# Hybrid layer: gated convolution, gated recurrence, cross-attention and normalisations

A Trainium2 kernel in raw Bass, and a series of changes to it. Each change is traced through the code, then its result is given.

The kernel walks the input projection in 8 pairs of 24 weight units, then runs the output projection, the attention heads and a last projection. SP loads each unit into a ring of 4 `raw` slots, ScalarE rounds it into `w_hi`, VectorE writes the remainder into `w_lo`, and PE multiplies both into the PSUM tensor `acc`. Within a pair, VectorE and ScalarE also run the convolutions, the gates and the recurrence, while Pool loads gate weights and the columns of `memb`. Several SBUF tiles share bytes through nested allocation scopes. All order between engines comes from counted semaphores such as `units_used`, `acc_freed`, `gates_done` and `mem_landed`.

## The inputs

The reference program's inputs, by name, type and shape:

~~~text
x: float32 [1, 256, 2048]
mem: float32 [1, 256, 2048]
norm_mix_g: float32 [1, 2048]
w_in: float32 [1, 2048, 12288]
conv_a_w: float32 [1, 3, 2048]
conv_a_b: float32 [1, 2048]
conv_b_w: float32 [1, 4, 2048]
conv_b_b: float32 [1, 2048]
w_rgate: float32 [1, 16, 128, 128]
b_rgate: float32 [1, 2048]
w_igate: float32 [1, 16, 128, 128]
b_igate: float32 [1, 2048]
lru_lambda: float32 [1, 2048]
w_out: float32 [1, 4096, 2048]
norm_x_g: float32 [1, 2048]
norm_mem_g: float32 [1, 2048]
w_q: float32 [1, 2048, 2048]
w_kv: float32 [1, 2048, 4096]
w_o: float32 [1, 2048, 2048]
norm_f_g: float32 [2048]
~~~

## The kernel

This version passes the check below. Parts that the changes do not touch are left out, as marked.

~~~python
from contextlib import ExitStack
import numpy as np
import concourse.bass as bass
from concourse import mybir
from concourse.alu_op_type import AluOpType as ALU
F32 = mybir.dt.float32
F32R = mybir.dt.float32r
ACT = mybir.ActivationFunctionType
AX_X = mybir.AxisListType.X
P = 128
EPS = 1e-6
LRU_C = 8.0
HEADS = 4
def hybrid_layer(nc, x, mem, norm_mix_g, w_in, conv_a_w, conv_a_b, conv_b_w, conv_b_b,
                 w_rgate, b_rgate, w_igate, b_igate, lru_lambda, w_out,
                 norm_x_g, norm_mem_g, w_q, w_kv, w_o, norm_f_g, out):
    S, D = x.shape[1], x.shape[2]
    M = mem.shape[1]
    assert x.shape[0] == 1 and M == S and S == 2 * P
    TT = S // P
    KD = D // P
    KM = w_out.shape[1] // P
    UW = 1024
    PW = 256
    PK = UW // PW
    PU = KD // PK
    MW = 512
    MK = UW // MW
    MT = PW // P
    RING = 4
    HD = D // HEADS
    HC = HD // P
    SCORE_SCALE = float(HD) ** -0.5
    PAIRS = D // PW
    NG = D // MW
    KINDS = (4, 5, 0, 2, 1, 3)
    U_PAIR = len(KINDS) * PU
    U_OUT = PAIRS * U_PAIR
    U_GO = KM // MK
    U_K0 = U_OUT + NG * U_GO
    U_KH = (HD // PW) * PU
    U_V = KD // MK
    U_HEAD = U_KH + U_V + U_KH
    U_ATT = U_K0 + U_KH
    U_LAST = U_ATT + (HEADS - 1) * U_HEAD
    U_WO = U_LAST + U_KH + U_V
    U_END = U_WO + NG * U_V
# ... lines 48 to 53 left out
    with ExitStack() as ctx:
        def sb(name, shape, dt=F32, stack=ctx):
            return stack.enter_context(nc.sbuf_tensor(name, shape, dt))
        def sem(name):
            return ctx.enter_context(nc.semaphore(name))
# ... lines 59 to 69 left out
        TURNS_BEFORE = (range(0, 8), range(8, 12), range(12, 16), ())
        WEIGH_LAST = 2
        UNITS_AMID = (3, 7, 11, 15)
        SOFTPLUS_AMID = 7
        H_TURNS = (range(0, 2), range(2, 4), range(4, 6), range(6, 8), range(8, 11), range(11, 14), range(14, 16), ())
# ... lines 75 to 77 left out
        VN = {n: KD * k for k, n in enumerate(
            ["mix_g", "x_g", "mem_g", "aw0", "aw1", "aw2", "ab", "bw0", "bw1", "bw2", "bw3", "bb", "br", "bi", "lam"])}
        VN["decay"] = VN["lam"] + KD
        def v_(name, m):
            return vflat[:, VN[name] + m:VN[name] + m + 1] if isinstance(m, int) else vflat[:, bass.ds(m + VN[name], 1)]
# ... lines 83 to 91 left out
        acc = ctx.enter_context(nc.psum_tensor("acc", [P, 2, 2, 512], F32))
        aux = ctx.enter_context(nc.psum_tensor("aux", [P, 4, 512], F32))
# ... lines 94 to 99 left out
        table_early = sem("table_early")
        ident_zero, ident_ready = sem("ident_zero"), sem("ident_ready")
        vrows_landed, vec_turned, vec_ready = sem("vrows_landed"), sem("vec_turned"), sem("vec_ready")
        softplus_act, softplus_pool, softplus_dve = sem("softplus_act"), sem("softplus_pool"), sem("softplus_dve")
        decay_ready = sem("decay_ready")
        x_landed = [[sem(f"x_landed{t}{c}") for c in range(2)] for t in range(TT)]
        x_scaled_pool = sem("x_scaled_pool")
        x_stat, x_scaled = sem("x_stat"), [sem(f"x_scaled{t}") for t in range(TT)]
        turn_done, turn_hi, turn_lo = sem("turn_done"), sem("turn_hi"), sem("turn_lo")
        pads_zero = sem("pads_zero")
        half_ready = sem("half_ready")
        gate_w_landed, gates_done = sem("gate_w_landed"), sem("gates_done")
        xc_hi_ready, xc_lo_ready, gw_hi_ready, gw_lo_ready = (sem("xc_hi_ready"), sem("xc_lo_ready"),
                                                              sem("gw_hi_ready"), sem("gw_lo_ready"))
        conv_b_step, gb_sig = sem("conv_b_step"), sem("gb_sig")
        gate_sig, tanh_ready = sem("gate_sig"), sem("tanh_ready")
        d1_ready, d_ready, s_ready, q_ready, a_ready = (sem("one_plus_t"), sem("d_ready"), sem("s_ready"),
                                                       sem("q_ready"), sem("a_ready"))
        mult_ready, mult_first, ixc_ready, u_ready = sem("mult_ready"), sem("mult_first"), sem("ixc_ready"), sem("u_ready")
        scanned, gb_silu, yb_ready, yb_hi, yb_lo = sem("scanned"), sem("gb_silu"), sem("yb_ready"), sem("yb_hi"), sem("yb_lo")
        cv_ready, conv_a_step, ba_conv, ga_sig = sem("cv_ready"), sem("conv_a_step"), sem("ba_conv"), sem("ga_sig")
        ga_silu, ya_ready, ya_hi, ya_lo = sem("ga_silu"), sem("ya_ready"), sem("ya_hi"), sem("ya_lo")
        mem_landed, mem_squared, mem_stat, mem_staged = (sem("mem_landed"), sem("mem_squared"), sem("mem_stat"),
                                                         sem("mem_staged"))
        h_squared, h_stat = sem("h_squared"), sem("h_stat")
        scores_done, score_max, exp_done, exp_scale = sem("scores_done"), sem("score_max"), sem("exp_done"), sem("exp_scale")
        kq_hi, kq_lo = sem("kq_hi"), sem("kq_lo")
        p_turned, pt_hi, pt_lo, v_hi_ready = sem("p_turned"), sem("pt_hi"), sem("pt_lo"), sem("v_hi_ready")
        pv_done, o_hi, o_lo = sem("pv_done"), sem("o_hi"), sem("o_lo")
        fg_landed, o_squared, f_stat = sem("fg_landed"), sem("o_squared"), sem("f_stat")
        first_tile, h_last, gained, out_dve, out_act, stored = (sem("first_tile"), sem("h_last"), sem("gained"),
                                                                sem("out_dve"), sem("out_act"), sem("stored"))
        with ExitStack() as with_mem:
            memb = sb("memb", [P, TT, D], stack=with_mem)
            with ExitStack() as first:
                xn = sb("xn", [P, TT, D], stack=first)
                sp = sb("sp", [P, 8, KD], stack=first)
                junk = sb("junk", [P, 2, D // 2], stack=first)
            with ExitStack() as mixer:
                def tile(name, pad=0, stack=mixer, dt=F32):
                    return sb(name, [P, MT, S + pad], dt, stack)
                half = tile("half")
                xb = tile("xb", 3)
                cv = tile("cv", 2)
                xc, g_pre = tile("xc"), tile("g_pre")
                with ExitStack() as after_gates:
                    g_sig, t2 = tile("g_sig", stack=after_gates), tile("t2", stack=after_gates)
                xc_hi, gw_hi = tile("xc_hi", dt=F32R), sb("gw_hi", [P, 2, MT, P], F32R, mixer)
                ig = tile("ig")
                with ExitStack() as after_gates:
                    dd = tile("dd", stack=after_gates)
                xc_lo = tile("xc_lo", dt=F32R)
                ss, qq, aa = (tile(n) for n in ("ss", "qq", "aa"))
                with ExitStack() as after_gates:
                    va = tile("va", stack=after_gates)
                gw_lo = sb("gw_lo", [P, 2, MT, P], F32R, mixer)
                gw = sb("gw", [P, 2, MT, P], stack=mixer)
                ba, ca, conv_a = t2, dd, ss
            with ExitStack() as later:
                stage = sb("stage", [P, TT, MW], stack=later)
                junk_a = sb("junk_a", [P, MW], stack=later)
        k_lo = sb("k_lo", [P, HC, M], F32R)
        q_lo = sb("q_lo", [P, HC, S], F32R)
        v_lo = sb("v_lo", [P, TT, HD], F32R)
        pT_lo = sb("pT_lo", [P, TT, S], F32R)
        half_k = sb("half_k", [P, MT, S])
        assert HC * (M + S) + TT * (HD + S) + MT * S == TT * D
        k_hi = sb("k_hi", [P, HC, M], F32R)
# ... lines 168 to 175 left out
        def _(sp_):
# ... lines 177 to 189 left out
            def unit(i, per, c, w, k0, nk, base, col, width):
                first_column = base + col
                if not isinstance(base, int):
                    first_column = sp_.snap(first_column)
                sp_.wait_ge(raw_freed, i * per + c + 1)
                if not isinstance(base, int) and k0 == col == 0:
                    sp_.sem_inc(wait_carrier, 1)
                dst = raw[:, c % RING, :].rearrange("p (k n) -> p k n", k=nk)
                src = w[:, k0:k0 + nk, bass.ds(first_column, width)]
                sp_.dma_start(dst, src).then_inc(raw_landed[c % RING], 16)
# ... lines 200 to 207 left out
            def keys(i, per, u, base, col, w):
                for g in range(HD // PW):
                    for q in range(PU):
                        unit(i, per, u + g * PU + q, w, q * PK, PK, base, col + g * PW, PW)
            def values(i, per, u, base, col, w):
                for q in range(U_V):
                    unit(i, per, u + q, w, q * MK, MK, base, col, MW)
# ... lines 215 to 223 left out
            for t in range(TT):
                for c in range(NG):
                    sp_.wait_ge((out_dve, out_act)[c % 2], t * (NG // 2) + c // 2 + 1)
                    cols = slice(c * MW, (c + 1) * MW)
                    sp_.dma_start(outs[:, t, cols], h[:, t, cols]).then_inc(stored, 16)
            sp_.wait_ge(stored, 16 * TT * NG)
        @block.gpsimd
        def _(pool):
            pool.memset(ident[:], 0.0).then_inc(ident_zero, 1)
            pool.wait_ge(ident_zero, 1)
            pool.affine_select(out=ident[:], in_=ident[:], compare_op=ALU.not_equal, fill=1.0, base=0,
                               pattern=[[-1, P]], channel_multiplier=1).then_inc(ident_ready, 1)
            def chain(ins):
                steps[0] += 1
                ins.then_inc(softplus_pool, 1)
                pool.wait_ge(softplus_pool, steps[0])
            def gate_weights(head):
                heads = slice(head, head + MT) if isinstance(head, int) else bass.ds(head, MT)
                for k, w in enumerate((w_rgate, w_igate)):
                    pool.dma_start(gw[:, k], w[0, heads].rearrange("m i j -> i m j")).then_inc(gate_w_landed, 16)
            pool.wait_ge(x_stat, 8)
            for c in range(D // 2, D, MW):
                nc.gpsimd.tensor_scalar(xn[:, 1, c:c + MW], h[:, 1, c:c + MW], x_rs[:, 1:2], None,
# ... lines 247 to 250 left out
            steps = [0]
            pool.wait_ge(softplus_act, 2)
            chain(nc.gpsimd.tensor_scalar(den, z, 1.0, 2.0, ALU.mult, ALU.add))
            pool.wait_ge(softplus_dve, 1)
            chain(nc.gpsimd.tensor_tensor(r, z, inv, ALU.mult))
            chain(nc.gpsimd.tensor_tensor(r2, r, r, ALU.mult))
            chain(nc.gpsimd.tensor_scalar(poly, r2, 1.0 / 19, 1.0 / 17, ALU.mult, ALU.add))
            for k in range(15, 0, -2):
                chain(nc.gpsimd.tensor_tensor(poly, poly, r2, ALU.mult))
                chain(nc.gpsimd.tensor_scalar(poly, poly, 1.0, 1.0 / k, ALU.mult, ALU.add))
            chain(nc.gpsimd.tensor_tensor(poly, poly, r, ALU.mult))
            chain(nc.gpsimd.tensor_scalar(neg, lam, -1.0, 0.0, ALU.mult, ALU.max))
            chain(nc.gpsimd.tensor_scalar(neg, neg, LRU_C / 2, 0.0, ALU.mult, ALU.add))
            chain(nc.gpsimd.tensor_scalar(poly, poly, LRU_C, 0.0, ALU.mult, ALU.add))
            nc.gpsimd.tensor_tensor(vflat[:, VN["decay"]:VN["decay"] + KD], poly, neg, ALU.add).then_inc(decay_ready, 1)
            def mem_columns(i):
                cols = bass.ds(i * PW, PW)
                pool.dma_start(memb[:, :, cols], ms[:, :, cols]).then_inc(mem_landed, 16)
            pool.wait_ge(units_used, 2 * PU)
            mem_columns(0)
            with pool.Fori(1, PAIRS) as i:
                pool.wait_ge(gates_done, i)
                gate_weights(i * MT)
                pool.wait_ge(mem_squared, i * TT)
                mem_columns(i)
            pool.wait_ge(turn_lo, 3 * KD)
            pool.dma_start(fg[:], norm_f_g.rearrange("(o d) -> o d", o=1).to_broadcast([P, D])).then_inc(fg_landed, 16)
        @block.tensor
        def _(pe):
            def project_unit(i, per, c, src, a, q):
                s = c % RING
                pe.wait_ge(raw_freed, i * per + c + 1 + RING)
                for kk in range(PK):
                    kc = q * PK + kk
                    for m in range(MT):
                        wh = w_hi[:, s, kk * PW + m * P:kk * PW + (m + 1) * P]
                        wl = w_lo[:, s, kk * PW + m * P:kk * PW + (m + 1) * P]
                        both = (acc[:, a, m, :], wh, src[:, kc].rearrange("p a b -> p (a b)"))
                        high = (acc[:, a, m, 0:S], wl, src[:, kc, 0, :])
                        last = kc == KD - 1
                        for o, l, r in ((high, both) if last else (both, high)):
                            mm = nc.tensor.matmul(o, l, r, start=kc == 0 and l is wh, stop=last and l is wh)
                mm.then_inc(units_used, 1)
            def mix_unit(i, per, c, src, a, q, nk, tiles=range(TT)):
                s = c % RING
# ... lines 296 to 305 left out
                if TT - 1 in tiles:
                    mm.then_inc(units_used, 1)
                return mm
            def turn(src, c):
                for t in range(TT):
                    mm = nc.tensor.transpose(aux[:, c % 4, t * P:(t + 1) * P], src[:, t, c * P:(c + 1) * P], ident[:])
                mm.then_inc(turn_done, 1)
            pe.wait_ge(ident_ready, 1)
            pe.wait_ge(vrows_landed, 16 * 11)
            for k in range(2):
                rows_k = P if k == 0 else (15 * KD - P)
                mm = nc.tensor.transpose(aux[:, 0, k * P:k * P + rows_k], vrows[0:rows_k, k, :], ident[0:rows_k, 0:rows_k])
            mm.then_inc(vec_turned, 1)
            def pair(i, first):
                for g in range(len(KINDS)):
                    pe.wait_ge(acc_freed, i * len(KINDS) + g + 1)
                    for q in range(PU):
                        c = g * PU + q
                        if first and c == 0:
                            pe.wait_ge(vec_ready, 1)
                        for k in (TURNS_BEFORE[c] if first and c < PU else ()):
                            if k % 4 == 0:
                                pe.wait_ge(x_scaled[0], k // 4 + 1)
                                if k < KD // 2:
                                    pe.wait_ge(x_scaled[1], k // 4 + 1)
                                else:
                                    pe.wait_ge(x_scaled_pool, (k - KD // 2) // 4 + 1)
                            if k >= 4:
                                pe.wait_ge(turn_lo, k - 3)
                            turn(xn, k)
                        if first and c < PU:
                            pe.wait_ge(turn_lo, (c + 1) * PK)
                        project_unit(i, U_PAIR, c, xT, g % 2, q)
                        if c == 8:
                            pe.wait_ge(gw_lo_ready, i + 1)
                            pe.wait_ge(xc_lo_ready, i + 1)
                            for k in range(2):
                                for m in range(MT):
                                    o = aux[:, k, m * S:(m + 1) * S]
                                    nc.tensor.matmul(o, gw_hi[:, k, m, :], xc_hi[:, m, :], start=True, stop=False)
                                    nc.tensor.matmul(o, gw_hi[:, k, m, :], xc_lo[:, m, :], start=False, stop=False)
                                    mm = nc.tensor.matmul(o, gw_lo[:, k, m, :], xc_hi[:, m, :], start=False, stop=True)
                            mm.then_inc(gates_done, 1)
            pair(0, True)
            with pe.Fori(1, PAIRS) as i:
                pair(i, False)
            G0 = PAIRS * len(KINDS)
            with pe.Fori(0, NG // 2) as i:
                for s in range(2):
                    pe.wait_ge(acc_freed, i * 2 + G0 + s + 1)
                    for q in range(U_GO):
                        if s == 0 and q == KD // MK - 1:
                            pe.wait_ge(ya_lo, PAIRS)
                        if s == 0 and q == U_GO - 1:
                            pe.wait_ge(yb_lo, PAIRS)
                        mix_unit(i, 2 * U_GO, U_OUT + s * U_GO + q, yT, s, q, KM)
                        if 4 <= q < 8:
# ... lines 363 to 365 left out
                            for t in range(TT):
                                mm = nc.tensor.transpose(aux[:, q - 4, t * P:(t + 1) * P],
                                                         stage[:, t, (q - 4) * P:(q - 3) * P], ident[:])
                            mm.then_inc(turn_done, 1)
            G0 += NG
            pe.wait_ge(turn_lo, 2 * KD)
# ... lines 372 to 381 left out
            def scores(halves):
                pe.wait_ge(kq_lo, halves + 4)
                for t in range(TT):
                    tile_ = slice(t * P, (t + 1) * P)
                    for d in range(HC):
                        o = aux[:, 0, t * M:(t + 1) * M]
                        nc.tensor.matmul(o, q_hi[:, d, tile_], k_hi[:, d, :], start=d == 0, stop=False)
                        nc.tensor.matmul(o, q_hi[:, d, tile_], k_lo[:, d, :], start=False, stop=False)
                        mm = nc.tensor.matmul(o, q_lo[:, d, tile_], k_hi[:, d, :], start=False, stop=d == HC - 1)
                mm.then_inc(scores_done, 1)
            def turn_p(i):
                pe.wait_ge(exp_scale, i * 3 + 3)
                for mk in range(TT):
                    for t in range(TT):
                        mm = nc.tensor.transpose(aux[:, 1, mk * S + t * P:mk * S + (t + 1) * P],
                                                 pp[:, t, mk * P:(mk + 1) * P], ident[:])
                mm.then_inc(p_turned, 1)
            def weigh_values(i, groups):
                pe.wait_ge(pt_lo, i + 1)
                pe.wait_ge(acc_freed, groups + 5)
                for d in range(HC):
                    o = aux[:, 2 + d // 2, (d % 2) * S:(d % 2 + 1) * S]
                    for mk in range(TT):
                        vh, vl = (w[:, mk, d * P:(d + 1) * P] for w in (v_hi, v_lo))
                        nc.tensor.matmul(o, vh, pT_hi[:, mk, :], start=mk == 0, stop=False)
                        nc.tensor.matmul(o, vh, pT_lo[:, mk, :], start=False, stop=False)
                        mm = nc.tensor.matmul(o, vl, pT_hi[:, mk, :], start=False, stop=mk == TT - 1)
                mm.then_inc(pv_done, 1)
            def queries_values(i, per, u, groups, head):
                for g in range(2):
                    pe.wait_ge(acc_freed, groups + g + 1)
                    for q in range(PU):
                        project_unit(i, per, u + g * PU + q, hT, g, q)
                pe.wait_ge(acc_freed, groups + 3)
                for q in range(U_V):
                    mix_unit(i, per, u + U_KH + q, xT, 0, q, KD)
                    if q == 1:
                        scores(head * 4)
                    if q == 5:
                        turn_p(head)
# ... lines 422 to 434 left out
            for n in range(NG):
                pe.wait_ge(acc_freed, G0 + n + 1)
                for q in range(U_V):
                    if n == NG - 1 and q == U_V - RING:
                        for t in range(TT):
                            for k in range(q, U_V):
                                mm = mix_unit(0, 0, U_WO + n * U_V + k, oT, (n + 1) % 2, k, KD, [t])
                            if t == 0:
                                mm.then_inc(first_tile, 1)
                        break
                    if n == 0:
# ... lines 446 to 450 left out
        def _(act):
            def high(i, per, c):
                s = c % RING
                act.wait_ge(raw_landed[s], i * (per // RING * 16) + (c // RING + 1) * 16)
                if c >= RING:
                    act.wait_ge(units_used, i * per + c + 1 - RING)
                nc.scalar.activation(w_hi[:, s, :], raw[:, s, :], ACT.Copy).then_inc(hi_ready, 1)
            act.wait_ge(raw_freed, RING)
            nc.scalar.activation(start[:, 2:3], start[:, 0:1], ACT.Sqrt).then_inc(table_early, 1)
# ... lines 460 to 470 left out
            def turned_high(dst, gain, count, bank):
                act.wait_ge(turn_done, count)
                nc.scalar.activation(dst, aux[:, bank, 0:S], ACT.Copy, scale=gain).then_inc(turn_hi, 1)
            def softplus_exp():
                lam = vflat[:, VN["lam"]:VN["lam"] + KD]
                nc.scalar.activation(sp[:, 0, :], lam, ACT.Abs).then_inc(softplus_act, 1)
                act.wait_ge(softplus_act, 1)
                nc.scalar.activation(sp[:, 1, :], sp[:, 0, :], ACT.Exp, scale=-1.0).then_inc(softplus_act, 1)
# ... lines 479 to 481 left out
                    high(0, 0, UNITS_AMID.index(c))
                if c == SOFTPLUS_AMID:
                    softplus_exp()
            def copy_half(dst, a, freed):
                act.wait_ge(acc_freed, freed)
                nc.scalar.activation(dst[:], acc[:, a, :, S:2 * S], ACT.Copy).then_inc(half_ready, 1)
            with act.Fori(0, PAIRS) as i:
                for c in range(U_PAIR):
                    high(i, U_PAIR, c + RING)
                    g = c // PU
                    if c % PU == PU - 1:
                        copy_half(half, g % 2, i * len(KINDS) + 2 + g)
                    if c == 4:
                        act.wait_ge(gate_w_landed, i * 32 + 32)
                        nc.scalar.activation(gw_hi[:], gw[:], ACT.Copy).then_inc(gw_hi_ready, 1)
                    if c == 5:
                        act.wait_ge(conv_b_step, i * 8 + 8)
                        nc.scalar.activation(xc_hi[:], xc[:], ACT.Copy).then_inc(xc_hi_ready, 1)
                    if c == 9:
                        act.wait_ge(gates_done, i + 1)
                        for m in range(MT):
                            nc.scalar.activation(t2[:, m, :], aux[:, 0, m * S:(m + 1) * S], ACT.Sigmoid,
                                                 bias=v_("br", i * MT + m)).then_inc(gate_sig, 1)
                            nc.scalar.activation(ig[:, m, :], aux[:, 1, m * S:(m + 1) * S], ACT.Sigmoid,
                                                 bias=v_("bi", i * MT + m)).then_inc(gate_sig, 1)
                        act.wait_ge(gate_sig, i * 4 + 4)
                        act.wait_ge(decay_ready, 1)
                        for m in range(MT):
                            nc.scalar.activation(t2[:, m, :], t2[:, m, :], ACT.Tanh,
                                                 scale=v_("decay", i * MT + m)).then_inc(tanh_ready, 1)
                    if c == 10:
                        act.wait_ge(acc_freed, i * len(KINDS) + 4)
                        nc.scalar.activation(g_sig[:], g_pre[:], ACT.Sigmoid).then_inc(gb_sig, 1)
                    if c == 12:
                        act.wait_ge(q_ready, i + 1)
                        nc.scalar.activation(qq[:], qq[:], ACT.Sqrt, scale=-4.0).then_inc(mult_ready, 1)
                    if c in (16, 20):
                        t = (c - 16) // 4
                        if c == 16:
                            act.wait_ge(mem_landed, i * 16 + 16)
                        nc.scalar.activation(aux[:, 2 + t, 0:PW], memb[:, t, bass.ds(i * PW, PW)], ACT.Square,
                                             accum_out=m_ss[:, t, bass.ds(i, 1)]).then_inc(mem_squared, 1)
                        act.wait_ge(mem_squared, i * TT + t + 1)
                    if c == 15:
                        act.wait_ge(yb_ready, i + 1)
                        nc.scalar.activation(yT[:, bass.ds(i * MT + KD, MT), 0, :], qq[:], ACT.Copy).then_inc(yb_hi, 1)
                    if c == 23:
                        act.wait_ge(acc_freed, i * len(KINDS) + 8)
                        nc.scalar.activation(g_sig[:], g_pre[:], ACT.Sigmoid).then_inc(ga_sig, 1)
                        act.wait_ge(ya_ready, i + 1)
                        nc.scalar.activation(yT[:, bass.ds(i * MT, MT), 0, :], va[:], ACT.Copy).then_inc(ya_hi, 1)
            HALVES = PAIRS * len(KINDS)
            act.wait_ge(mem_stat, 2)
            nc.scalar.activation(m_rt, m_rs, ACT.Sqrt).then_inc(mem_stat, 1)
            with act.Fori(0, NG // 2) as i:
                for s in range(2):
                    for q in range(U_GO):
# ... lines 539 to 544 left out
                        if q == U_GO - 1:
                            act.wait_ge(acc_freed, i * 2 + HALVES + s + 3)
                            for t in range(TT):
                                nc.scalar.activation(junk_a[:], h[:, t, bass.ds(i * (2 * MW) + s * MW, MW)], ACT.Square,
                                                     accum_out=h_ss[:, t, bass.ds(i * 2 + s, 1)]).then_inc(h_squared, 1)
                                act.wait_ge(h_squared, i * 4 + 2 * s + t + 1)
            def split_half(a, freed, dst, halves, unit=None):
                if not isinstance(halves, int) or halves > 0:
                    act.wait_ge(kq_lo, halves)
                copy_half(half_k, a, freed)
                if unit is not None:
                    high(*unit)
                act.wait_ge(acc_freed, freed + 1)
                nc.scalar.activation(dst, half_k[:], ACT.Copy).then_inc(kq_hi, 1)
            for c in range(U_KH):
                for k in H_TURNS[c]:
# ... lines 561 to 567 left out
            def softmax(i):
                act.wait_ge(score_max, i * 2 + 2)
                for t in range(TT):
                    nc.scalar.activation(pp[:, t, :], aux[:, 0, t * M:(t + 1) * M], ACT.Exp, bias=s_nmax[:, t:t + 1],
                                         scale=h_sc[:, t:t + 1], accum_out=s_sum[:, t:t + 1]).then_inc(exp_done, 1)
            def queries_values(i, per, u, groups, head):
                for c in range(U_KH + U_V):
# ... lines 575 to 580 left out
                    if c == U_KH + 6:
                        act.wait_ge(p_turned, head + 1)
                        nc.scalar.activation(pT_hi[:].rearrange("p a b -> p (a b)"), aux[:, 1, :], ACT.Copy).then_inc(pt_hi, 1)
                    if c == U_KH + U_V - 1:
                        for t in range(TT):
                            nc.scalar.activation(v_hi[:, t, :], acc[:, 0, t, :], ACT.Copy).then_inc(v_hi_ready, 1)
            def heads_out(head):
                act.wait_ge(pv_done, head + 1)
                for b in range(2):
                    o = oT[:, bass.ds(head * HC + 2 * b, 2), 0, :] if not isinstance(head, int) else \
                        oT[:, head * HC + 2 * b:head * HC + 2 * b + 2, 0, :]
                    nc.scalar.activation(o, aux[:, 2 + b, :].rearrange("p (a b) -> p a b", a=2), ACT.Copy).then_inc(o_hi, 1)
# ... lines 593 to 623 left out
            for t in range(TT):
# ... lines 625 to 631 left out
                for c in range(1, NG, 2):
                    cols = slice(c * MW, (c + 1) * MW)
                    nc.scalar.activation(h[:, t, cols], memb[:, t, cols], ACT.Copy, scale=f_rs[:, t:t + 1]).then_inc(out_act, 1)
        @block.vector
        def _(dve):
            v = nc.vector
            def low(i, per, c):
                s = c % RING
                dve.wait_ge(hi_ready, i * per + c + 1)
                v.tensor_tensor(w_lo[:, s, :], raw[:, s, :], w_hi[:, s, :].bitcast(F32), ALU.subtract).then_inc(raw_freed, 1)
            v.memset(start[:, 0:1], 0.0).then_inc(raw_freed, RING)
            v.memset(start[:, 1:2], 0.0).then_inc(acc_freed, 2)
# ... lines 644 to 653 left out
            dve.wait_ge(vec_turned, 1)
            v.tensor_copy(vflat[:, 0:15 * KD], aux[:, 0, 0:15 * KD]).then_inc(vec_ready, 1)
            dve.wait_ge(x_stat, 8)
            for c in range(0, D, MW):
                v.tensor_scalar(xn[:, 0, c:c + MW], h[:, 0, c:c + MW], x_rs[:, 0:1], None, ALU.mult).then_inc(x_scaled[0], 1)
            def turned_low(dst, hi, gain, count, bank):
                dve.wait_ge(turn_hi, count)
                v.scalar_tensor_tensor(out=dst, in0=aux[:, bank, 0:S], scalar=gain, in1=hi.bitcast(F32),
                                       op0=ALU.mult, op1=ALU.subtract).then_inc(turn_lo, 1)
            for c in range(KD):
                turned_low(xT[:, c, 1, :], xT[:, c, 0, :], v_("mix_g", c), c + 1, c % 4)
# ... lines 665 to 672 left out
            def add_half(dst, a, halves, half_tile, ready=None):
                dve.wait_ge(half_ready, halves)
                v.tensor_tensor(dst, acc[:, a, :, 0:S], half_tile[:], ALU.add).then_inc(acc_freed, 1)
            NK = len(KINDS)
            with dve.Fori(0, PAIRS) as i:
                def freed(g):
                    dve.wait_ge(acc_freed, i * NK + g + 3)
                for c in range(U_PAIR):
# ... lines 681 to 683 left out
                        freed(0)
                    if c in (3, 4):
                        for k in range(2 * (c - 3), 2 * (c - 3) + 2):
                            for m in range(MT):
                                if k == 0:
                                    v.tensor_scalar(xc[:, m, :], xb[:, m, 0:S], v_("bw0", i * MT + m),
                                                    v_("bb", i * MT + m), ALU.mult, ALU.add).then_inc(conv_b_step, 1)
                                else:
                                    dve.wait_ge(conv_b_step, i * 8 + MT * (k - 1) + m + 1)
                                    v.scalar_tensor_tensor(out=xc[:, m, :], in0=xb[:, m, k:k + S],
                                                           scalar=v_(f"bw{k}", i * MT + m), in1=xc[:, m, :],
                                                           op0=ALU.mult, op1=ALU.add).then_inc(conv_b_step, 1)
                    if c == 5:
                        dve.wait_ge(gw_hi_ready, i + 1)
                        v.tensor_tensor(gw_lo[:], gw[:], gw_hi[:].bitcast(F32), ALU.subtract).then_inc(gw_lo_ready, 1)
                    if c == 6:
                        dve.wait_ge(decay_ready, 1)
                        dve.wait_ge(xc_hi_ready, i + 1)
                        v.tensor_tensor(xc_lo[:], xc[:], xc_hi[:].bitcast(F32), ALU.subtract).then_inc(xc_lo_ready, 1)
                    if c == 7:
                        dve.wait_ge(half_ready, i * NK + 2)
                        v.tensor_tensor(g_pre[:], acc[:, 1, :, 0:S], half[:], ALU.add).then_inc(acc_freed, 1)
                    if c == 10:
                        dve.wait_ge(tanh_ready, i * 2 + 2)
                        v.tensor_scalar(dd[:], t2[:], 1.0, None, ALU.add).then_inc(d1_ready, 1)
                        dve.wait_ge(d1_ready, i + 1)
                        v.reciprocal(dd[:], dd[:]).then_inc(d_ready, 1)
                    if c == 11:
                        dve.wait_ge(d_ready, i + 1)
                        v.tensor_tensor(ss[:], t2[:], dd[:], ALU.mult).then_inc(s_ready, 1)
                        dve.wait_ge(s_ready, i + 1)
                        v.scalar_tensor_tensor(out=qq[:], in0=ss[:], scalar=1.0, in1=ss[:], op0=ALU.subtract,
                                               op1=ALU.mult).then_inc(q_ready, 1)
                        v.tensor_scalar(aa[:], ss[:], -2.0, 1.0, ALU.mult, ALU.add).then_inc(a_ready, 1)
                        v.tensor_tensor(ig[:], ig[:], xc[:], ALU.mult).then_inc(ixc_ready, 1)
                    if c == 11:
                        add_half(va[:], 0, i * NK + 3, half)
                    if c == 13:
                        dve.wait_ge(mult_ready, i + 1)
                        v.memset(qq[:, :, 0:1], 1.0).then_inc(mult_first, 1)
                        dve.wait_ge(mult_first, i + 1)
                        dve.wait_ge(ixc_ready, i + 1)
                        v.tensor_tensor(ig[:], ig[:], qq[:], ALU.mult).then_inc(u_ready, 1)
                        dve.wait_ge(u_ready, i + 1)
                        dve.wait_ge(a_ready, i + 1)
# ... lines 729 to 731 left out
                    if c == 14:
                        dve.wait_ge(gb_sig, i + 1)
                        v.tensor_tensor(g_pre[:], g_pre[:], g_sig[:], ALU.mult).then_inc(gb_silu, 1)
                        dve.wait_ge(gb_silu, i + 1)
                        dve.wait_ge(scanned, i * 2 + 2)
                        v.tensor_tensor(qq[:], dd[:], g_pre[:], ALU.mult).then_inc(yb_ready, 1)
                    if c == 15:
                        ky = bass.ds(i * MT + KD, MT)
                        dve.wait_ge(yb_hi, i + 1)
                        v.tensor_tensor(yT[:, ky, 1, :], qq[:], yT[:, ky, 0, :].bitcast(F32), ALU.subtract).then_inc(yb_lo, 1)
                    if c == 15:
                        add_half(ca[:], 1, i * NK + 4, half)
                        freed(3)
                        v.tensor_tensor(cv[:, :, 2:S + 2], ca[:], va[:], ALU.mult).then_inc(cv_ready, 1)
                    if c in (16, 17, 18):
                        k = c - 16
# ... lines 748 to 763 left out
                    if c == 23:
                        dve.wait_ge(half_ready, i * NK + 6)
                        v.tensor_tensor(g_pre[:], acc[:, 1, :, 0:S], half[:], ALU.add).then_inc(acc_freed, 1)
                        freed(5)
                        dve.wait_ge(ba_conv, i + 1)
                        v.tensor_tensor(va[:], conv_a[:], g_pre[:], ALU.mult).then_inc(ga_silu, 1)
                        dve.wait_ge(ga_silu, i + 1)
                        dve.wait_ge(ga_sig, i + 1)
                        v.tensor_tensor(va[:], va[:], g_sig[:], ALU.mult).then_inc(ya_ready, 1)
                        ky = bass.ds(i * MT, MT)
                        dve.wait_ge(ya_hi, i + 1)
                        v.tensor_tensor(yT[:, ky, 1, :], va[:], yT[:, ky, 0, :].bitcast(F32), ALU.subtract).then_inc(ya_lo, 1)
            G0 = PAIRS * NK
            dve.wait_ge(mem_squared, PAIRS * TT)
# ... lines 778 to 804 left out
            def stat(total, parts, mean, count_sem, first, wait):
                v.tensor_reduce(total, parts, AX_X, ALU.add).then_inc(count_sem, 1)
                dve.wait_ge(count_sem, first + 1)
                v.tensor_scalar(mean, total, 1.0 / D, EPS, ALU.mult, ALU.add).then_inc(count_sem, 1)
            def sum_half(a, group, halves, hi, lo, before, unit=None):
                add_half(half_k[:], a, halves, half_k)
                if unit is not None:
                    low(*unit)
                dve.wait_ge(acc_freed, group + 3)
                dve.wait_ge(kq_hi, before + 1)
                v.tensor_tensor(lo, half_k[:], hi.bitcast(F32), ALU.subtract).then_inc(kq_lo, 1)
# ... lines 816 to 860 left out
            def heads_out(head):
                for b in range(2):
                    kc = slice(head * HC + 2 * b, head * HC + 2 * b + 2) if isinstance(head, int) else bass.ds(head * HC + 2 * b, 2)
                    dve.wait_ge(o_hi, head * 2 + b + 1)
                    v.tensor_tensor(oT[:, kc, 1, :], aux[:, 2 + b, :].rearrange("p (a b) -> p a b", a=2),
                                    oT[:, kc, 0, :].bitcast(F32), ALU.subtract).then_inc(o_lo, 1)
# ... lines 867 to 917 left out
_INS = ['x', 'mem', 'norm_mix_g', 'w_in', 'conv_a_w', 'conv_a_b', 'conv_b_w', 'conv_b_b', 'w_rgate', 'b_rgate',
        'w_igate', 'b_igate', 'lru_lambda', 'w_out', 'norm_x_g', 'norm_mem_g', 'w_q', 'w_kv', 'w_o', 'norm_f_g']
def kernel(**inputs):
# ... lines 921 to 924 left out
    for name in _INS:
        a = np.ascontiguousarray(inputs[name])
        arrays[f"in_{name}_dram"] = a
        args.append(nc.dram_tensor(f"in_{name}_dram", a.shape, mybir.dt.from_np(a.dtype), kind="ExternalInput").ap())
    shape = np.shape(inputs["x"])
    out = nc.dram_tensor("out_0_dram", shape, F32, kind="ExternalOutput").ap()
# ... lines 931 to 934 left out
~~~

## The check

Each version is built for the chip and then run in the instruction-level simulator with its race detector on. The run must end, and the outputs must be finite and agree with the reference within bounds. A version can fail by a data race (a PSUM bank conflict among them), a semaphore race, a deadlock, NaN or inf, wrong values, a read of memory that it has not written, or a refusal by the build. The simulator fills memory that was never written with NaN and refuses most reads of bytes that still belong to an earlier tile.

## Change 1, to the kernel above

~~~diff
--- before.py
+++ after.py
@@ -271,7 +271,6 @@
             with pool.Fori(1, PAIRS) as i:
                 pool.wait_ge(gates_done, i)
                 gate_weights(i * MT)
-                pool.wait_ge(mem_squared, i * TT)
                 mem_columns(i)
             pool.wait_ge(turn_lo, 3 * KD)
             pool.dma_start(fg[:], norm_f_g.rearrange("(o d) -> o d", o=1).to_broadcast([P, D])).then_inc(fg_landed, 16)
~~~

The change removes the Pool loop's wait on `mem_squared`, so only `gates_done` paces the calls of `mem_columns(i)`. Two things are to be checked: whether each `mem_landed` count that ScalarE awaits can be reached only once the `memb` columns it then squares have landed, and whether each `mem_columns(i)` writes only `memb` columns that no engine may still be reading.

`mem_columns(0)` is issued once `units_used` reaches 8 and adds 16 to `mem_landed`. Pool then enters its loop. For `i = 1` it waits for `gates_done` >= 1, issues the gate weights and issues `mem_columns(1)`, which adds another 16 to the same semaphore. PE gives `gates_done` 1 at `c == 8` of pair 0, after waits on `gw_lo_ready` and `xc_lo_ready`, whereas ScalarE first asks for `mem_landed` at `c == 16`. The deleted line asked for `mem_squared` >= 2, a count that the two Squares of pair 0 give behind that request.

Both column DMAs can therefore be in flight together. The Trainium skill's DMA page says that each of 16 engines posts its own +1, and that two DMAs in flight on one semaphore can fill each other's count. Ten increments from the first and six from the second make 16, so ScalarE's wait for 16 no longer names one DMA, and the Square can read columns 0 to 255 before they have landed.

The destinations are disjoint: `mem_columns(i)` writes 256 columns from `i * PW`, the block that pair `i` squares. The count alone breaks.

Verdict: it fails with a semaphore race.

Result: the version failed with a semaphore race.

~~~text
SemaphoreRace: Activation (I-6534) waits for semaphore $164 mem_landed >= 16, which can be met by Pool (I-930) (incremented it to 16) and also by Pool (I-951) (incremented it to 32): on hardware the wait may pass after either.
~~~

## Change 2, to the kernel above

This one passes the check and is taken as given; a later change starts from it.

~~~diff
--- before.py
+++ after.py
@@ -263,16 +263,11 @@
             chain(nc.gpsimd.tensor_scalar(neg, neg, LRU_C / 2, 0.0, ALU.mult, ALU.add))
             chain(nc.gpsimd.tensor_scalar(poly, poly, LRU_C, 0.0, ALU.mult, ALU.add))
             nc.gpsimd.tensor_tensor(vflat[:, VN["decay"]:VN["decay"] + KD], poly, neg, ALU.add).then_inc(decay_ready, 1)
-            def mem_columns(i):
-                cols = bass.ds(i * PW, PW)
-                pool.dma_start(memb[:, :, cols], ms[:, :, cols]).then_inc(mem_landed, 16)
-            pool.wait_ge(units_used, 2 * PU)
-            mem_columns(0)
+            pool.wait_ge(units_used, PU)
+            pool.dma_start(memb[:], ms).then_inc(mem_landed, 16)
             with pool.Fori(1, PAIRS) as i:
                 pool.wait_ge(gates_done, i)
                 gate_weights(i * MT)
-                pool.wait_ge(mem_squared, i * TT)
-                mem_columns(i)
             pool.wait_ge(turn_lo, 3 * KD)
             pool.dma_start(fg[:], norm_f_g.rearrange("(o d) -> o d", o=1).to_broadcast([P, D])).then_inc(fg_landed, 16)
         @block.tensor
@@ -336,7 +331,7 @@
                         if first and c < PU:
                             pe.wait_ge(turn_lo, (c + 1) * PK)
                         project_unit(i, U_PAIR, c, xT, g % 2, q)
-                        if c == 8:
+                        if c == 7:
                             pe.wait_ge(gw_lo_ready, i + 1)
                             pe.wait_ge(xc_lo_ready, i + 1)
                             for k in range(2):
@@ -497,7 +492,7 @@
                     if c == 5:
                         act.wait_ge(conv_b_step, i * 8 + 8)
                         nc.scalar.activation(xc_hi[:], xc[:], ACT.Copy).then_inc(xc_hi_ready, 1)
-                    if c == 9:
+                    if c == 8:
                         act.wait_ge(gates_done, i + 1)
                         for m in range(MT):
                             nc.scalar.activation(t2[:, m, :], aux[:, 0, m * S:(m + 1) * S], ACT.Sigmoid,
@@ -509,7 +504,7 @@
                         for m in range(MT):
                             nc.scalar.activation(t2[:, m, :], t2[:, m, :], ACT.Tanh,
                                                  scale=v_("decay", i * MT + m)).then_inc(tanh_ready, 1)
-                    if c == 10:
+                    if c == 9:
                         act.wait_ge(acc_freed, i * len(KINDS) + 4)
                         nc.scalar.activation(g_sig[:], g_pre[:], ACT.Sigmoid).then_inc(gb_sig, 1)
                     if c == 12:
@@ -518,7 +513,7 @@
                     if c in (16, 20):
                         t = (c - 16) // 4
                         if c == 16:
-                            act.wait_ge(mem_landed, i * 16 + 16)
+                            act.wait_ge(mem_landed, 16)
                         nc.scalar.activation(aux[:, 2 + t, 0:PW], memb[:, t, bass.ds(i * PW, PW)], ACT.Square,
                                              accum_out=m_ss[:, t, bass.ds(i, 1)]).then_inc(mem_squared, 1)
                         act.wait_ge(mem_squared, i * TT + t + 1)
@@ -703,7 +698,7 @@
                     if c == 7:
                         dve.wait_ge(half_ready, i * NK + 2)
                         v.tensor_tensor(g_pre[:], acc[:, 1, :, 0:S], half[:], ALU.add).then_inc(acc_freed, 1)
-                    if c == 10:
+                    if c == 9:
                         dve.wait_ge(tanh_ready, i * 2 + 2)
                         v.tensor_scalar(dd[:], t2[:], 1.0, None, ALU.add).then_inc(d1_ready, 1)
                         dve.wait_ge(d1_ready, i + 1)
~~~

## Change 3, on top of change 2

This one passes the check and is taken as given; some later changes start from it.

~~~diff
--- before.py
+++ after.py
@@ -109,8 +109,6 @@
         pads_zero = sem("pads_zero")
         half_ready = sem("half_ready")
         gate_w_landed, gates_done = sem("gate_w_landed"), sem("gates_done")
-        xc_hi_ready, xc_lo_ready, gw_hi_ready, gw_lo_ready = (sem("xc_hi_ready"), sem("xc_lo_ready"),
-                                                              sem("gw_hi_ready"), sem("gw_lo_ready"))
         conv_b_step, gb_sig = sem("conv_b_step"), sem("gb_sig")
         gate_sig, tanh_ready = sem("gate_sig"), sem("tanh_ready")
         d1_ready, d_ready, s_ready, q_ready, a_ready = (sem("one_plus_t"), sem("d_ready"), sem("s_ready"),
@@ -141,18 +139,8 @@
                 half = tile("half")
                 xb = tile("xb", 3)
                 cv = tile("cv", 2)
-                xc, g_pre = tile("xc"), tile("g_pre")
-                with ExitStack() as after_gates:
-                    g_sig, t2 = tile("g_sig", stack=after_gates), tile("t2", stack=after_gates)
-                xc_hi, gw_hi = tile("xc_hi", dt=F32R), sb("gw_hi", [P, 2, MT, P], F32R, mixer)
-                ig = tile("ig")
-                with ExitStack() as after_gates:
-                    dd = tile("dd", stack=after_gates)
-                xc_lo = tile("xc_lo", dt=F32R)
-                ss, qq, aa = (tile(n) for n in ("ss", "qq", "aa"))
-                with ExitStack() as after_gates:
-                    va = tile("va", stack=after_gates)
-                gw_lo = sb("gw_lo", [P, 2, MT, P], F32R, mixer)
+                xc, g_pre, g_sig = tile("xc"), tile("g_pre"), tile("g_sig")
+                t2, ig, dd, ss, qq, aa, va = (tile(n) for n in ("t2", "ig", "dd", "ss", "qq", "aa", "va"))
                 gw = sb("gw", [P, 2, MT, P], stack=mixer)
                 ba, ca, conv_a = t2, dd, ss
             with ExitStack() as later:
@@ -332,14 +320,12 @@
                             pe.wait_ge(turn_lo, (c + 1) * PK)
                         project_unit(i, U_PAIR, c, xT, g % 2, q)
                         if c == 7:
-                            pe.wait_ge(gw_lo_ready, i + 1)
-                            pe.wait_ge(xc_lo_ready, i + 1)
+                            pe.wait_ge(gate_w_landed, i * 32 + 32)
+                            pe.wait_ge(conv_b_step, i * 8 + 8)
                             for k in range(2):
                                 for m in range(MT):
-                                    o = aux[:, k, m * S:(m + 1) * S]
-                                    nc.tensor.matmul(o, gw_hi[:, k, m, :], xc_hi[:, m, :], start=True, stop=False)
-                                    nc.tensor.matmul(o, gw_hi[:, k, m, :], xc_lo[:, m, :], start=False, stop=False)
-                                    mm = nc.tensor.matmul(o, gw_lo[:, k, m, :], xc_hi[:, m, :], start=False, stop=True)
+                                    mm = nc.tensor.matmul(aux[:, k, m * S:(m + 1) * S], gw[:, k, m, :], xc[:, m, :],
+                                                          start=True, stop=True)
                             mm.then_inc(gates_done, 1)
             pair(0, True)
             with pe.Fori(1, PAIRS) as i:
@@ -486,12 +472,6 @@
                     g = c // PU
                     if c % PU == PU - 1:
                         copy_half(half, g % 2, i * len(KINDS) + 2 + g)
-                    if c == 4:
-                        act.wait_ge(gate_w_landed, i * 32 + 32)
-                        nc.scalar.activation(gw_hi[:], gw[:], ACT.Copy).then_inc(gw_hi_ready, 1)
-                    if c == 5:
-                        act.wait_ge(conv_b_step, i * 8 + 8)
-                        nc.scalar.activation(xc_hi[:], xc[:], ACT.Copy).then_inc(xc_hi_ready, 1)
                     if c == 8:
                         act.wait_ge(gates_done, i + 1)
                         for m in range(MT):
@@ -688,13 +668,6 @@
                                     v.scalar_tensor_tensor(out=xc[:, m, :], in0=xb[:, m, k:k + S],
                                                            scalar=v_(f"bw{k}", i * MT + m), in1=xc[:, m, :],
                                                            op0=ALU.mult, op1=ALU.add).then_inc(conv_b_step, 1)
-                    if c == 5:
-                        dve.wait_ge(gw_hi_ready, i + 1)
-                        v.tensor_tensor(gw_lo[:], gw[:], gw_hi[:].bitcast(F32), ALU.subtract).then_inc(gw_lo_ready, 1)
-                    if c == 6:
-                        dve.wait_ge(decay_ready, 1)
-                        dve.wait_ge(xc_hi_ready, i + 1)
-                        v.tensor_tensor(xc_lo[:], xc[:], xc_hi[:].bitcast(F32), ALU.subtract).then_inc(xc_lo_ready, 1)
                     if c == 7:
                         dve.wait_ge(half_ready, i * NK + 2)
                         v.tensor_tensor(g_pre[:], acc[:, 1, :, 0:S], half[:], ALU.add).then_inc(acc_freed, 1)
~~~

## Change 4, on top of change 3

~~~diff
--- before.py
+++ after.py
@@ -109,6 +109,8 @@
         pads_zero = sem("pads_zero")
         half_ready = sem("half_ready")
         gate_w_landed, gates_done = sem("gate_w_landed"), sem("gates_done")
+        xc_hi_ready, xc_lo_ready, gw_hi_ready, gw_lo_ready = (sem("xc_hi_ready"), sem("xc_lo_ready"),
+                                                              sem("gw_hi_ready"), sem("gw_lo_ready"))
         conv_b_step, gb_sig = sem("conv_b_step"), sem("gb_sig")
         gate_sig, tanh_ready = sem("gate_sig"), sem("tanh_ready")
         d1_ready, d_ready, s_ready, q_ready, a_ready = (sem("one_plus_t"), sem("d_ready"), sem("s_ready"),
@@ -134,8 +136,8 @@
                 sp = sb("sp", [P, 8, KD], stack=first)
                 junk = sb("junk", [P, 2, D // 2], stack=first)
             with ExitStack() as mixer:
-                def tile(name, pad=0, stack=mixer, dt=F32):
-                    return sb(name, [P, MT, S + pad], dt, stack)
+                def tile(name, pad=0):
+                    return sb(name, [P, MT, S + pad], stack=mixer)
                 half = tile("half")
                 xb = tile("xb", 3)
                 cv = tile("cv", 2)
@@ -484,7 +486,7 @@
                         for m in range(MT):
                             nc.scalar.activation(t2[:, m, :], t2[:, m, :], ACT.Tanh,
                                                  scale=v_("decay", i * MT + m)).then_inc(tanh_ready, 1)
-                    if c == 9:
+                    if c == 10:
                         act.wait_ge(acc_freed, i * len(KINDS) + 4)
                         nc.scalar.activation(g_sig[:], g_pre[:], ACT.Sigmoid).then_inc(gb_sig, 1)
                     if c == 12:
~~~

The change declares four semaphores again, reduces `tile` to a name and a pad, and moves the first `g_sig` sigmoid from `c == 9` to `c == 10`. Two things are to be checked: whether `gb_sig` still reaches VectorE's wait at `c == 14` before `g_pre` is overwritten, and whether every remaining `tile` call fits the shorter signature and yields the same F32 buffer.

ScalarE's sigmoid at `c == 10` waits for `acc_freed` >= `i * 6 + 4`. In pair 0 the count starts at 2, VectorE's `freed(0)` asks for 3 ahead of the convolution, and the `g_pre` add at VectorE's `c == 7` makes 4. That add needs `half_ready` 2, which ScalarE gives at `c == 7`, three steps earlier. Before its `c == 14`, VectorE's printed waits on ScalarE end with `mult_ready`, given at `c == 12` behind `q_ready`, and ScalarE reaches that in program order after the sigmoid. At `c == 14` VectorE waits for `gb_sig` >= `i + 1` and then multiplies into `g_pre` in place, so the sigmoid has read `g_pre` first. The old `g_sig` is free as well, because ScalarE awaited `ya_ready` at `c == 23` of the preceding pair.

The calls are `tile("half")`, `tile("xb", 3)`, `tile("cv", 2)`, three single names, and `tile(n)` over seven names. All pass a name and at most a pad. `sb` supplies F32 by default and receives `stack=mixer`, so shapes and order are the same. The four semaphores match the number that the kernel above declares.

Verdict: it passes the check.

Result: the version passed the check.

## Change 5, to the kernel above

~~~diff
--- before.py
+++ after.py
@@ -509,7 +509,7 @@
                         for m in range(MT):
                             nc.scalar.activation(t2[:, m, :], t2[:, m, :], ACT.Tanh,
                                                  scale=v_("decay", i * MT + m)).then_inc(tanh_ready, 1)
-                    if c == 10:
+                    if c == 9:
                         act.wait_ge(acc_freed, i * len(KINDS) + 4)
                         nc.scalar.activation(g_sig[:], g_pre[:], ACT.Sigmoid).then_inc(gb_sig, 1)
                     if c == 12:
~~~

The change moves ScalarE's first `g_sig` sigmoid in each pair from `c == 10` to `c == 9`, behind the gate activations. Two things are to be checked: whether `g_sig`, which may share bytes with `xc_hi`, is written only after every read of `xc_hi` has finished, and whether the `acc_freed` wait can be met at `c == 9` without a later ScalarE step and implies a complete `g_pre`.

`g_sig` and `xc_hi` are each the first allocation at the same point of the `mixer` stack, with 512 four-byte elements per partition. `xc_hi` is read by VectorE at `c == 6`, which then gives `xc_lo_ready`, and by PE's gate matmuls at `c == 8`. PE awaits `xc_lo_ready` >= `i + 1` before those matmuls, and the last of them adds to `gates_done`; the TensorE page states that matmuls complete in program order. ScalarE's gate block at `c == 9` starts with `act.wait_ge(gates_done, i + 1)`, and the sigmoid follows it in the same step. Both readers have finished when `g_sig` is written.

For the second wait, `acc_freed` starts at 2 and gains 6 in each pair. In pair 0, VectorE's `freed(0)` sees 3 before the convolution, and the `g_pre` add at `c == 7` carries the increment to 4. That add waits for `half_ready` 2, which `copy_half` gives at ScalarE's `c == 7`, ahead of `c == 9`. The awaited `i * 6 + 4` is thus reachable, and it arrives on completion of the instruction that writes `g_pre`.

Verdict: it passes the check.

Result: the version passed the check.

## Change 6, on top of change 3

~~~diff
--- before.py
+++ after.py
@@ -134,8 +134,8 @@
                 sp = sb("sp", [P, 8, KD], stack=first)
                 junk = sb("junk", [P, 2, D // 2], stack=first)
             with ExitStack() as mixer:
-                def tile(name, pad=0, stack=mixer, dt=F32):
-                    return sb(name, [P, MT, S + pad], dt, stack)
+                def tile(name, pad=0):
+                    return sb(name, [P, MT, S + pad], stack=mixer)
                 half = tile("half")
                 xb = tile("xb", 3)
                 cv = tile("cv", 2)
@@ -251,8 +251,11 @@
             chain(nc.gpsimd.tensor_scalar(neg, neg, LRU_C / 2, 0.0, ALU.mult, ALU.add))
             chain(nc.gpsimd.tensor_scalar(poly, poly, LRU_C, 0.0, ALU.mult, ALU.add))
             nc.gpsimd.tensor_tensor(vflat[:, VN["decay"]:VN["decay"] + KD], poly, neg, ALU.add).then_inc(decay_ready, 1)
-            pool.wait_ge(units_used, PU)
-            pool.dma_start(memb[:], ms).then_inc(mem_landed, 16)
+            def mem_columns(i):
+                cols = bass.ds(i * PW, PW)
+                pool.dma_start(memb[:, :, cols], ms[:, :, cols]).then_inc(mem_landed, 16)
+            pool.wait_ge(units_used, 2 * PU)
+            mem_columns(0)
             with pool.Fori(1, PAIRS) as i:
                 pool.wait_ge(gates_done, i)
                 gate_weights(i * MT)
~~~

The change reduces `tile` to a name and a pad, and replaces the whole-`memb` DMA by `mem_columns(0)`, issued after `2 * PU` units. Two things are to be checked: whether every column of `memb` that the Square activations and later steps read has been written by a DMA, and whether every remaining `tile` call fits the shorter signature and yields the same F32 buffer.

The assert on `HC * (M + S)` fixes `D` at 2048, and `PW` is 256, so `PAIRS` is 8. `mem_columns(0)` writes `memb[:, :, 0:256]` and adds 16 to `mem_landed`. Pool's loop for `i` from 1 to 7 then holds two statements, the wait on `gates_done` and `gate_weights(i * MT)`, so `mem_columns` is called once. The DMA that it replaces filled `memb[:]`, all 2048 columns.

ScalarE is unchanged: at `c == 16` every pair waits for `mem_landed` >= 16 and squares `memb[:, t, bass.ds(i * PW, PW)]`. Pair 0 reads columns 0 to 255, which have landed. In pair 1 the wait is already satisfied by the same 16, and the Square with `t = 0` reads columns 256 to 511 of `memb`, which the single DMA did not reach. Those bytes are unwritten, so whatever they hold would be summed into `m_ss`.

The `tile` calls pass a name and, for `xb` and `cv`, a pad of 3 and 2. `sb` defaults to F32 and gets `stack=mixer`, so those buffers are the same. The fault is the seven missing column blocks.

Verdict: it reads memory that it has not written, or goes out of bounds.

Result: the version read memory that it had not written, or went out of bounds.

~~~text
RuntimeError: Attempt to read data for sbuf tensor memb (id: 17) accessed memory that's uninitialized
~~~
